# A change to a kernel

A Trainium2 kernel in Tile. Each change is traced through the code before it is run; then its result is given, and at the end why.

## The inputs

From the reference program:

~~~python
D_MODEL = 1024
BATCH = 1
SEQ = 1024
DEPTH = 1
N_MEM = 256
D_MIX = D_MODEL
D_A = D_MIX // 4
D_B = D_MIX // 4
D_C = D_MIX // 2
H_A = 4
H_B = 4
H_C = 4
DH_A = D_A // H_A
DH_B = D_B // H_B
DH_C = D_C // H_C
CHUNK = 128
CONV_B = 31
CONV_C = 4
CONV_F = 3
N_XHEADS = 4
DH_X = D_MODEL // N_XHEADS
D_FF = ((8 * D_MODEL // 3 + 255) // 256) * 256
D_IN = 2 * D_A + 2 * D_B + 2 * D_C + 2 * H_C
RMS_EPS = 1e-6
LN_EPS = 1e-5
kernel_name = "hybrid_gmlp_conformer_mlstm_trunk"
_drawn_inputs = setup_inputs
def setup_inputs(seed: int = 0) -> dict:
    key = jax.random.key(seed)
    ks = iter(jax.random.split(key, 48))
    def nrm(shape, scale):
        return jax.random.normal(next(ks), shape, jnp.float32) * scale
    L = DEPTH
    return {
        "x": nrm((BATCH, SEQ, D_MODEL), 1.0),
        "mem": nrm((BATCH, N_MEM, D_MODEL), 1.0),
        "norm_mix_g": 1.0 + nrm((L, D_MODEL), 0.02),
        "w_in": nrm((L, D_MODEL, D_IN), D_MODEL ** -0.5),
        "b_igate": nrm((L, H_C), 0.1),
        "b_fgate": jax.random.uniform(next(ks), (L, H_C), jnp.float32, 3.0, 6.0),
        "ln_a_g": 1.0 + nrm((L, D_A), 0.02),
        "ln_a_b": nrm((L, D_A), 0.02),
        "w_s": nrm((L, H_A, CHUNK, CHUNK), CHUNK ** -0.5),
        "b_s": 1.0 + nrm((L, H_A, CHUNK), 0.1),
        "conv_b_w": nrm((L, CONV_B, D_B), CONV_B ** -0.5),
        "conv_b_b": nrm((L, D_B), 0.02),
        "gn_b_g": 1.0 + nrm((L, D_B), 0.02),
        "gn_b_b": nrm((L, D_B), 0.02),
        "conv_c_w": nrm((L, CONV_C, D_C), CONV_C ** -0.5),
        "conv_c_b": nrm((L, D_C), 0.02),
        "w_q_c": nrm((L, H_C, DH_C, DH_C), DH_C ** -0.5),
        "w_k_c": nrm((L, H_C, DH_C, DH_C), DH_C ** -0.5),
        "w_v_c": nrm((L, H_C, DH_C, DH_C), DH_C ** -0.5),
        "hn_c_g": 1.0 + nrm((L, D_C), 0.02),
        "skip_c": 1.0 + nrm((L, D_C), 0.02),
        "w_out": nrm((L, D_MIX, D_MODEL), D_MIX ** -0.5),
        "norm_x_g": 1.0 + nrm((L, D_MODEL), 0.02),
        "norm_mem_g": 1.0 + nrm((L, D_MODEL), 0.02),
        "w_xq": nrm((L, D_MODEL, D_MODEL), D_MODEL ** -0.5),
        "w_xkv": nrm((L, D_MODEL, 2 * D_MODEL), D_MODEL ** -0.5),
        "w_xo": nrm((L, D_MODEL, D_MODEL), D_MODEL ** -0.5),
        "norm_ffn_g": 1.0 + nrm((L, D_MODEL), 0.02),
        "w_up": nrm((L, D_MODEL, 2 * D_FF), D_MODEL ** -0.5),
        "conv_f_w": nrm((L, CONV_F, D_FF), CONV_F ** -0.5),
        "conv_f_b": nrm((L, D_FF), 0.02),
        "w_down": nrm((L, D_FF, D_MODEL), D_FF ** -0.5),
        "final_g": 1.0 + nrm((D_MODEL,), 0.02),
    }
def setup_inputs(seed=0):
    import zlib
    import numpy as np
    out = dict(_drawn_inputs(seed))
    spreads = {}
    factors = {'norm_mix_g': 2.946,
     'b_igate': 192.335,
     'ln_a_g': 8.0,
     'ln_a_b': 8.0,
     'conv_b_b': 5.063,
     'gn_b_g': 8.0,
     'gn_b_b': 8.0,
     'conv_c_b': 4.638,
     'hn_c_g': 8.0,
     'skip_c': 8.0,
     'norm_x_g': 8.0,
     'norm_mem_g': 8.0,
     'norm_ffn_g': 13.346,
     'conv_f_b': 16.62,
     'final_g': 20.624}
    for name, (base, spread) in spreads.items():
        noise = np.random.default_rng([zlib.crc32(name.encode()), seed]).standard_normal(out[name].shape)
        drawn = base * np.exp(spread * noise) if base else spread * noise
        out[name] = __import__('jax').numpy.asarray(drawn.astype(out[name].dtype))
    for name, factor in factors.items():
        out[name] = (out[name] * factor).astype(out[name].dtype)
    return out
~~~

## The kernel

This version passes the check below. Parts that the changes do not touch are left out, as marked.

~~~python
from contextlib import ExitStack
import concourse.bass as bass
from concourse import mybir
from concourse.masks import make_identity
F32 = mybir.dt.float32
F32R = mybir.dt.float32r
AF = mybir.ActivationFunctionType
ALU = mybir.AluOpType
AX = mybir.AxisListType
PSUM = bass.MemoryType.PSUM
P = 128
D = 1024
KT = D // P
S = 1024
TN = 512
WARM = 11
TB = 512
NB = S // TB
NM = 256
NCH = S // P
HC = 4
# ... lines 22 to 27 stand in the diff
OUT_A, OUT_B = 6, 2
T4, T2 = 6, 4
YA, YB, YH = 4, 2, 4
SEQ = [("v",), ("gates",), ("conv", 0), ("conv", 1), ("head", 0), ("head", 1), ("out", 0), ("norm", 0),
       ("head", 2), ("u", 0), ("out", 1), ("out", 2), ("u", 1), ("norm", 1), ("head", 3), ("out", 3)]
TILES = dict(conv=lambda j: [4 + j, 6 + j], v=lambda: [2, 3], head=lambda j: [8 + j], out=lambda j: [12 + j],
             u=lambda j: [j])
XLOAD = [2, 3, 5, 7, 8, 9, 10, 11]
C_MIX, C_X, C_MEM, C_FFN, C_FIN = 0, 8, 16, 24, 32
# ... lines 37 to 39 left out
C_CCW = C_GNB + 2
# ... lines 41 to 43 left out
C_CBB = C_SKIP + 4
C_CFW = C_CBB + 2
C_CFB = C_CFW + 3 * NFF
C_GATE = C_CFB + NFF
C_LNG = C_GATE + 8
C_LNB = C_LNG + 2
C_BS = C_LNB + 2
C_BM = C_BS + 256
C_SG = C_BM + 8
C_SN = C_SG + 2
# ... lines 54 to 61 stand in the diff
        i = len(self.made)
        nc = self.nc
        src = self.srcs[i]
# ... lines 65 to 73 stand in the diff
            lo = self.pool.tile([P, 1088], F32R, tag="wlo", name=f"wlo{i}")
        if len(src.shape) == 3:
            parts = [(slice(0, src.shape[1] * src.shape[2]), src)]
        elif i == 0:
            parts = [(slice(0, 512), src[:, 0:512]), (slice(512, 1024), src[:, 512:1024])]
        else:
            parts = [(slice(0, src.shape[1]), src)]
        for j, (s, part) in enumerate(parts):
            dst = raw[:, s]
            if len(src.shape) == 3:
                dst = dst.rearrange("p (x m) -> p x m", x=src.shape[1])
            nc.sync.dma_start(out=dst, in_=part)
            for f in between[j:j + 1]:
                f()
            eng = nc.vector.tensor_copy if i == 0 else nc.scalar.copy
            eng(out=hi[:, s], in_=raw[:, s])
            nc.vector.tensor_tensor(out=lo[:, s], in0=raw[:, s], in1=hi[:, s].bitcast(F32), op=ALU.subtract)
        self.made.append((hi, lo))
    @staticmethod
    def small(src):
        return len(src.shape) == 3
    def fill(self):
        while len(self.made) < len(self.srcs):
            if sum(not self.small(src) for src in self.srcs[self.at:len(self.made)]) > self.ahead:
                break
            self._issue()
    def next(self):
        self.fill()
        self.at += 1
        return self.made[self.at - 1]
def trunk(ctx, tc, a, outT, outN):
    nc = tc.nc
    mm = nc.tensor.matmul
    V, A, G = nc.vector, nc.scalar, nc.gpsimd
# ... lines 108 to 114 stand in the diff
    def acc_ps(name):
        return pacc.tile([P, TB], F32, tag="acc", name=name)
    def ms_ps(name):
        return pms.tile([P, TB], F32, tag="ms", name=name)
    start = ExitStack()
    sp = start.enter_context(tc.tile_pool(name="start", bufs=1))
    cst = const.tile([P, C_ALL], F32, name="cst")
    nc.sync.dma_start(out=cst[:, 0:C_CBW], in_=a["cst"][:, 0:C_CBW])
# ... lines 123 to 134 stand in the diff
        pair = [2 * hd, 2 * hd + 1]
        ksrc = [kvd[4 * hd:4 * hd + 2].rearrange("x p m -> p x m")] + [a["w_xqT"][i] for i in pair]
        vsrc = [kvd[4 * hd + 2:4 * hd + 4].rearrange("x p m -> p x m")] + [a["w_xo"][i] for i in pair]
        if hd == 0:
            wo = [a["w_out"][n] for n in range(8)]
# ... lines 140 to 152 stand in the diff
    def split(hi, lo, src):
        A.copy(out=hi, in_=src)
        V.tensor_tensor(out=lo, in0=src, in1=hi.bitcast(F32), op=ALU.subtract)
    mhl = (sp.tile([P, KT, NM], F32R, name="mhi"), sp.tile([P, KT, NM], F32R, name="mlo"))
    def split_mem(ks):
        for k in ks:
            splitg(mhl[0][:, k], mhl[1][:, k], memT[:, k], col(C_MEM + k))
    def load_mem(k):
        nc.sync.dma_start(out=memT[:, k:k + 2], in_=msrc[:, k:k + 2])
    st.raws, st.nraw = sp, 4
    ones = const.tile([P, P], F32, name="ones")
    V.memset(ones, 1.0)
    ps = ms_ps("warm")
    for i in range(WARM):
        mm(ps[:, 0:P], lhsT=ones, rhs=ones, start=True, stop=True)
    scr = sp.tile([P, 1], F32, name="scr")
    A.activation(out=scr, in_=ones[:, 0:1], func=AF.Identity)
    split_mem(range(0, 2))
    st._issue([lambda: (load_mem(2), split_mem([2, 3])), lambda: (load_mem(4), split_mem([4, 5]))])
    st._issue()
# ... lines 173 to 175 left out
    ident = const.tile([P, P], F32, name="ident")
    make_identity(nc, ident)
    onesr = const.tile([P, P], F32R, name="onesr")
    V.tensor_copy(out=onesr, in_=ones)
    mhalf = const.tile([P, 32], F32, name="mhalf")
    V.memset(mhalf, -0.5)
    def mm3(ps, w, x, ws, xs, first, last):
        mm(ps, lhsT=ws(w[0]), rhs=xs(x[0]), start=first, stop=False)
        mm(ps, lhsT=ws(w[0]), rhs=xs(x[1]), start=False, stop=False)
        mm(ps, lhsT=ws(w[1]), rhs=xs(x[0]), start=False, stop=last)
    def gemm(ps, w, x, ks=range(KT)):
        ks = list(ks)
        for i, k in enumerate(ks):
            mm3(ps, w, x, lambda t: t[:, k * P:(k + 1) * P], lambda t: t[:, k, :], i == 0, i == len(ks) - 1)
    def rstd(dst, src, mul, eps, n, pool):
        t = pool.tile([P, 32], F32, tag="rstd", name="rstd", bufs=2)
        V.tensor_scalar(out=t[:, :n], in0=src, scalar1=mul, scalar2=eps, op0=ALU.mult, op1=ALU.add)
        G.tensor_tensor(out=dst, in0=t[:, :n], in1=mhalf[:, :n], op=ALU.pow)
    def sumsq(acc, src, first, pool, eng=G):
        if first:
            A.activation(out=acc, in_=src, func=AF.Square)
        else:
            n = acc.shape[-1]
            sq = pool.tile([P, TB], F32, tag="sq", name="sq", bufs=2)
            A.activation(out=sq[:, :n], in_=src, func=AF.Square)
            eng.tensor_tensor(out=acc, in0=acc, in1=sq[:, :n], op=ALU.add)
    def rms_tok(rs, acc, nt, pool):
        ps = ms_ps("ssq")
        for t in range(nt):
            mm(ps[:, t:t + 1], lhsT=acc[:, t * P:(t + 1) * P], rhs=ones[:, 0:1], start=True, stop=True)
        rstd(rs, ps[:, 0:nt], 1.0 / D, EPS_RMS, nt, pool)
    def rms_bc(dst, rs, nt, pool, tag="sq"):
        rh = pool.tile([P, 4], F32R, tag="rh", name="rh")
        rl = pool.tile([P, 4], F32, tag="rl", name="rl")
        V.tensor_copy(out=rh[:, 0:nt], in_=rs)
        V.tensor_tensor(out=rl[:, 0:nt], in0=rs, in1=rh[:, 0:nt].bitcast(F32), op=ALU.subtract)
        ps = ms_ps("rsb")
        for i, r in enumerate((rh.bitcast(F32), rl)):
            dg = pool.tile([P, 4, P], F32R, tag=tag, name="dg", bufs=2 if tag == "sq" else T2)
            for t in range(nt):
                V.tensor_scalar(out=dg[:, t], in0=ident, scalar1=r[:, t:t + 1], scalar2=None, op0=ALU.mult)
            mm(ps[:, :nt * P], lhsT=onesr, rhs=dg[:, 0:nt, :].rearrange("p t c -> p (t c)"), start=i == 0, stop=i == 1)
        if dst is None:
            return ps[:, :nt * P]
        A.copy(out=dst, in_=ps[:, :nt * P])
    x = [big.tile([P, KT, TB], F32, tag="b16", name=f"x{b}") for b in range(NB)]
# ... lines 222 to 228 left out
    rsb = const.tile([P, NB, TB], F32, name="rsb")
    hn = [(big.tile([P, KT, TB], F32R, tag="b16", name=f"h1hi{b}"),
           big.tile([P, KT, TB], F32R, tag="b16", name=f"h1lo{b}")) for b in range(NB)]
    sqx = [sp.tile([P, TB], F32, name=f"sqx{b}") for b in range(NB)]
    wait = []
    for n in range(16):
# ... lines 235 to 242 left out
        ps = acc_ps("kv")
        gemm(ps[:, :NM], w, mhl)
        def put(n=n, ps=ps):
            kv = rsb[:, n // 2 % 2, n % 2 * NM:(n % 2 + 1) * NM]
            V.tensor_tensor(out=kv, in0=ps[:, :NM], in1=rsmb, op=ALU.mult)
            nc.scalar.dma_start(out=kvd[4 * (n % 8 // 2) + 2 * (n // 8) + n % 2], in_=kv)
        wait.append(put)
        if n == 1:
            rms_tok(rsm, sqm, 2, sp)
        if n == 2:
            rms_bc(rsmb, rsm, 2, sp)
        if n > 1:
            for f in wait:
                f()
            wait = []
        if n == 12:
            st.raws, st.nraw = wst, 2
        if n - 2 in XLOAD:
            k = XLOAD.index(n - 2)
            for b in range(NB):
                splitg(hn[b][0][:, k], hn[b][1][:, k], x[b][:, k], col(C_MIX + k))
# ... lines 264 to 279 stand in the diff
    V.tensor_scalar(out=cst[:, HALF0:HALF1], in0=cst[:, HALF0:HALF1], scalar1=0.5, scalar2=None, op0=ALU.mult)
    start.close()
    mix = ExitStack()
    mp = mix.enter_context(tc.tile_pool(name="mix", bufs=2))
    def t4(name, bufs=None):
        return mp.tile([P, 1040], F32, tag="t4", name=name, bufs=T4)
    def t2(name):
        return mp.tile([P, TB], F32, tag="t2", name=name, bufs=T2)
    for h in range(4):
        G.affine_select(out=wsT[:, h], in_=wsT[:, h], pattern=[[1, P]], compare_op=ALU.is_ge, fill=0.0,
                        base=0, channel_multiplier=-1)
    y = [big.tile([P, KT, TB], F32, tag="b16", name=f"y{b}") for b in range(NB)]
    def small(name, n, p=P, bufs=1):
        return mp.tile([p, n], F32, name=name, bufs=bufs)
    emt, atok, wg, dec = small("emt", 32), small("atok", 32), small("wg", 32), small("dec", 32)
    mb = small("mb", 64)
    Mb = mp.tile([64, NCH, P], F32R, name="Mb", bufs=1)
    def blockrows(dst, src):
        n = src.shape[0]
        V.tensor_tensor(out=dst, in0=src[:, None, :].to_broadcast([n, NCH, P]),
# ... lines 300 to 304 left out
        A.activation(out=lab, in_=ftok, func=AF.Abs)
        A.activation(out=lab, in_=lab, func=AF.Exp, scale=-1.0)
        A.activation(out=lab, in_=lab, func=AF.Ln, bias=ones[:, 0:1])
        V.tensor_scalar(out=lmn, in0=ftok, scalar1=0.0, scalar2=None, op0=ALU.min)
        V.tensor_tensor(out=lf, in0=lmn, in1=lab, op=ALU.subtract)
        yield
        ps = ms_ps("grow")
# ... lines 312 to 314 left out
        A.copy(out=grow, in_=ps[0:32, 0:256])
        gx = t2("gx")
        bc, ar, cm, Mr = (gx[0:32, i * P:(i + 1) * P] for i in range(4))
        V.tensor_tensor_scan(out=bc, data0=ones[0:32, :], data1=grow[:, P:], initial=0.0, op0=ALU.mult, op1=ALU.add)
        V.tensor_tensor(out=ar, in0=grow[:, 0:P], in1=bc, op=ALU.subtract)
        V.tensor_tensor_scan(out=cm, data0=ar, data1=ar, initial=-3.0e38, op0=ALU.max, op1=ALU.max)
        yield
        ps = ms_ps("r1")
# ... lines 323 to 325 left out
        A.copy(out=r1, in_=ps[0:1, 0:64])
# ... lines 327 to 332 left out
        V.tensor_copy(out=r2[:, 0:32].rearrange("p (h c) -> p h c", c=8)[:, :, 1:8],
                      in_=mnx.rearrange("p (h c) -> p h c", c=8)[:, :, 0:7])
        V.tensor_tensor(out=r2[:, 32:64], in0=r2[:, 0:32], in1=r1[:, 32:64], op=ALU.max)
        yield
        ps = ms_ps("mb")
        mm(ps[:, 0:64], lhsT=ones[0:1, :], rhs=r2, start=True, stop=True)
        A.copy(out=mb, in_=ps[:, 0:64])
        ps = ms_ps("mc")
        mm(ps[0:32, 0:1], lhsT=r2[:, 0:32], rhs=ones[0:1, 0:1], start=True, stop=True)
        mcol = small("mcol", 1, 32)
        A.copy(out=mcol, in_=ps[0:32, 0:1])
        V.tensor_scalar(out=Mr, in0=cm, scalar1=mcol, scalar2=None, op0=ALU.max)
        V.tensor_tensor(out=bc, in0=bc, in1=Mr, op=ALU.add)
        yield
        ps = ms_ps("tk")
        nc.tensor.transpose(ps[:, 0:32], bc, ident[0:32, 0:32])
        nc.tensor.transpose(ps[:, 32:64], ar, ident[0:32, 0:32])
        A.activation(out=emt, in_=ps[:, 0:32], func=AF.Exp, scale=-1.0)
        A.copy(out=atok, in_=ps[:, 32:64])
        V.tensor_tensor(out=wg, in0=atok, in1=mb[:, 32:64], op=ALU.subtract)
        A.activation(out=wg, in_=wg, func=AF.Exp)
        V.tensor_tensor(out=dec, in0=mb[:, 0:32], in1=mb[:, 32:64], op=ALU.subtract)
        A.activation(out=dec, in_=dec, func=AF.Exp)
        Mh = mp.tile([32, P], F32R, tag="mhgh", name="Mh", bufs=1)
        V.tensor_copy(out=Mh, in_=Mr)
        blockrows(Mb[0:32], Mh.bitcast(F32))
        V.tensor_tensor(out=Mr, in0=Mr, in1=Mh.bitcast(F32), op=ALU.subtract)
# ... lines 360 to 381 left out
        V.tensor_tensor(out=dst, in0=ps, in1=rsb[:, b], op=ALU.mult)
    def silu2(dst, u, th):
        V.scalar_tensor_tensor(out=dst, in0=th, scalar=1.0, in1=u, op0=ALU.add, op1=ALU.mult)
    def head(j):
# ... lines 386 to 396 left out
        for b in range(NB):
            u = y[b][:, 4 + j]
            for k in range(4):
                src, wk = xc[:, b * TB + k:b * TB + k + TB], col(C_CCW + 4 * j + k)
# ... lines 401 to 433 left out
        for b in range(NB):
# ... lines 435 to 437 left out
            wi = t2("wi")
            c0 = 1 if b == 0 else 0
            for c in range(c0, 4):
                r = r0 + 4 * b + c
                A.activation(out=wi[:, c * P:(c + 1) * P], in_=ps[:, c * P:(c + 1) * P], func=AF.Exp,
                             bias=mb[:, r:r + 1])
# ... lines 444 to 449 left out
            for c in range(4):
                r = r0 + 4 * b + c
                A.activation(out=wt[:, c * P:(c + 1) * P], in_=ps[:, c * P:(c + 1) * P], func=AF.Exp,
                             bias=atok[:, r:r + 1])
# ... lines 454 to 464 left out
        for g0, g1 in ((0, 3), (3, 6), (6, 8)):
# ... lines 466 to 489 left out
    def head_out(j, oc, oc_evac, num3, mv):
# ... lines 491 to 494 left out
        V.scalar_tensor_tensor(out=dm, in0=den, scalar=-1.0, in1=den, op0=ALU.mult, op1=ALU.max)
        V.tensor_tensor(out=dm, in0=dm, in1=emt[:, r0:r0 + 8], op=ALU.max)
        V.reciprocal(out=dm, in_=dm)
        vr = mp.tile([P, NCH], F32, tag="vr", name="vr")
        V.tensor_tensor(out=vr, in0=mv[:, :, 1], in1=dm, op=ALU.mult)
        V.tensor_tensor(out=vr, in0=vr, in1=dm, op=ALU.mult)
        rr = mp.tile([P, NCH], F32, tag="rr", name="rr")
        rstd(rr, vr, 1.0, EPS_LN, NCH, mp)
        V.tensor_tensor(out=rr, in0=rr, in1=dm, op=ALU.mult)
        mr = mp.tile([P, NCH], F32, tag="mr", name="mr")
        V.scalar_tensor_tensor(out=mr, in0=mv[:, :, 0], scalar=-1.0, in1=rr, op0=ALU.mult, op1=ALU.mult)
        for c in range(NCH):
            A.activation(out=num3[:, c, 0:P], in_=num3[:, c, 0:P], func=AF.Identity, scale=rr[:, c:c + 1],
                         bias=mr[:, c:c + 1])
# ... lines 509 to 522 left out
    gr = small("gr", 16)
# ... lines 524 to 527 left out
        V.tensor_copy(out=geo[:, j, 0:1], in_=col(c0))
        V.tensor_tensor(out=geo[:, j, 1:16], in0=cst[:, c0 + 2:c0 + 31:2], in1=cst[:, c0 + 1:c0 + 31:2], op=ALU.add)
    def cb(name):
        return mp.tile([P, 1056], F32, tag="cb", name=name, bufs=4)
    def pairs(v):
        return v.rearrange("p (m e) -> p m e", e=2)
    def conv_b(j):
        at = cb("a")
        yp = cb("yp")
        X = [yp[:, 0:528], yp[:, 528:1056]]
# ... lines 538 to 550 left out
        bias = col(C_CBB + j)
        u = [pairs(y[b][:, 2 + j]) for b in range(NB)]
        def taps(dst, src, ws, first=None):
# ... lines 554 to 573 left out
    def conv_b_out(j):
        def mean(b):
# ... lines 576 to 579 left out
            sq = mp.tile([P, TB], F32, tag="tb", name="gsq", bufs=1)
# ... lines 581 to 587 left out
        def finish_b():
            for b in range(NB):
                sq = mean(b)
# ... lines 591 to 603 left out
                g = mp.tile([P, 1040], F32R, tag="t4", name="Gb", bufs=T4)[0:16, 0:S]
# ... lines 605 to 620 left out
    def gmlp():
# ... lines 622 to 654 left out
        ps = ms_ps("ws")
# ... lines 656 to 673 left out
        def finish_a():
            for _ in range(YA):
                yield
            for b in range(NB):
# ... lines 678 to 680 left out
    def gmlp_out(j, b, ps):
        t = t2("gl")
        scaled(t, b, ps)
        A.activation(out=t, in_=t, func=AF.Gelu)
        V.tensor_tensor(out=y[b][:, j], in0=t, in1=y[b][:, j], op=ALU.mult)
    made = {}
    def make_head(j):
        made[j] = head(j)
    steps = dict(conv=conv_b, norm=conv_b_out, v=gmlp, gates=lambda: staged(gating()), head=make_head,
                 out=lambda j: head_out(j, *made[j]), u=lambda j: ztile(lambda b, ps: gmlp_out(j, b, ps)))
    for name, *arg in SEQ:
        steps[name](*arg)
# ... lines 693 to 698 stand in the diff
    def new_hl(name, b):
        return (big.tile([P, KT, TB], F32R, tag="b16", name=f"{name}hi{b}"),
                big.tile([P, KT, TB], F32R, tag="b16", name=f"{name}lo{b}"))
    def resid(b, n, ps, s=slice(0, TB)):
        V.tensor_tensor(out=h[b][:, n, s], in0=h[b][:, n, s], in1=ps, op=ALU.add)
    def sq_tile(pool, name):
        return pool.tile([P, TB], F32, tag="sqa", name=name, bufs=2)
    korder = [6, 1, 0, 2, 4, 5, 7, 3]
    rs2 = const.tile([P, NCH], F32, name="rs2")
    rsn = const.tile([P, NCH], F32, name="rsn")
    yhl, h, h2 = [], [], []
    def split_y(b, i):
        k = korder[i]
        split(yhl[b][0][:, k], yhl[b][1][:, k], y[b][:, k])
    def split_h(b, n):
        splitg(h2[b][0][:, n], h2[b][1][:, n], h[b][:, n], col(C_X + n))
    def make_A(hd):
        kT = st.next()
        At = (ap.tile([P, KT, NM], F32R, tag="Ahi", name=f"Ahi{hd}", bufs=1),
# ... lines 718 to 720 left out
            ps = ms_ps("A")
# ... lines 722 to 728 left out
    def make_B(hd):
# ... lines 730 to 732 left out
        pss = [ms_ps("B0"), ms_ps("B1"), acc_ps("B2"), acc_ps("B3")]
# ... lines 734 to 739 left out
        for i, ps in enumerate(pss):
# ... lines 741 to 748 left out
    h.append(big.tile([P, KT, TB], F32, tag="b16", name="h0"))
# ... lines 750 to 753 left out
        V.tensor_scalar(out=rsn[:, bs], in0=rs2[:, bs], scalar1=-1.0 / 16, scalar2=None, op0=ALU.mult)
        V.tensor_scalar(out=rs2[:, bs], in0=rs2[:, bs], scalar1=1.0 / 16, scalar2=None, op0=ALU.mult)
    sq2 = []
    for b in range(NB):
# ... lines 758 to 778 left out
        if b == 0:
            h.append(big.tile([P, KT, TB], F32, tag="b16", name="h1"))
    for n in range(KT):
        split_h(1, n)
    pending = []
    def catch_up():
        todo, pending[:] = pending[:], []
        for f in todo:
            f()
    def scores(b, At, hook=None):
        pT = (ap.tile([P, 2, TB], F32R, tag="phi", name="phi"), ap.tile([P, 2, TB], F32R, tag="plo", name="plo"))
        pt = []
        for t2 in range(2):
# ... lines 792 to 806 left out
            for i in range(2):
                tt = 4 * b + 2 * t2 + i
                A.activation(out=pr[:, i], in_=ps3[:, i], func=AF.Exp, scale=rs2[:, tt:tt + 1], bias=mx[:, i:i + 1],
                             accum_out=sm[:, i:i + 1])
# ... lines 811 to 825 left out
    def att_out(b, Bt, pT, last=None, hook=None):
        for n in range(KT):
            if n in (1, 7):
                catch_up()
            if n == 5 and hook is not None:
                hook()
            ps = acc_ps("ao")
            for m in range(2):
                mm3(ps, Bt, pT, lambda t: t[:, m, n * P:(n + 1) * P], lambda t: t[:, m, :], m == 0, m == 1)
            resid(b, n, ps)
            if last is not None:
                last(b, n)
    pT = [scores(0, At), scores(1, At, lambda: scales2(1, sq2[1]))]
    for hd in range(1, NXH):
        An = make_A(hd)
        catch_up()
        npT = []
        for b in range(NB):
            att_out(b, Bt, pT[b])
# ... lines 845 to 984 stand in the diff
    f = {k: np.asarray(v) for k, v in inp.items()}
    o = {}
    def cols(v):
        return v.reshape(-1, P).T
    def ntiles(w):
        k, n = w.shape
        return np.ascontiguousarray(w.reshape(k // P, P, n // P, P).transpose(2, 1, 0, 3)).reshape(n // P, P, k)
    def full(v):
        return np.broadcast_to(v, (P,) + v.shape).reshape(P, -1)
    o["xT"] = np.ascontiguousarray(f["x"][0].T)
    o["memT"] = np.ascontiguousarray(f["mem"][0].T)
    w_in = f["w_in"][0]
    o["w_in"] = ntiles(w_in[:, :2048])
    vg = np.concatenate([w_in[:, 256:512], w_in[:, 2048:2056]], 1)
    o["w_vg"] = np.ascontiguousarray(vg.reshape(2, 4, P, 264).transpose(0, 2, 1, 3)).reshape(2, P, 1056)
    o["w_out"] = ntiles(f["w_out"][0])
    o["w_xkv"] = ntiles(f["w_xkv"][0])
    o["w_up"] = ntiles(f["w_up"][0])
# ... lines 1003 to 1008 stand in the diff
    gates = np.concatenate([f["b_igate"][0], f["b_fgate"][0]])
    parts = [
        cols(f["norm_mix_g"][0]), cols(f["norm_x_g"][0]), cols(f["norm_mem_g"][0]), cols(f["norm_ffn_g"][0]),
        cols(f["final_g"]),
        f["conv_b_w"][0].reshape(31, 2, P).transpose(2, 1, 0).reshape(P, 62),
        cols(f["gn_b_g"][0]), cols(f["gn_b_b"][0]),
        f["conv_c_w"][0].reshape(4, 4, P).transpose(2, 1, 0).reshape(P, 16),
        cols(f["conv_c_b"][0]), cols(f["hn_c_g"][0]), cols(f["skip_c"][0]), cols(f["conv_b_b"][0]),
        f["conv_f_w"][0].reshape(3, NFF, P).transpose(2, 1, 0).reshape(P, 3 * NFF),
        cols(f["conv_f_b"][0]),
        full(gates), cols(f["ln_a_g"][0]), cols(f["ln_a_b"][0]),
        np.repeat(f["b_s"][0].reshape(2, 2, P), 64, axis=1).transpose(1, 0, 2).reshape(P, 256),
    ]
    r = np.arange(P)
    parts += [np.equal.outer(r % 8, np.arange(8)), np.equal.outer(r // 8, np.arange(2)),
              -1 * np.equal.outer(r // 8 % 4, np.arange(4))]
    parts = [np.asarray(v, np.float32) for v in parts]
    o["gfin"] = np.ascontiguousarray(full(f["final_g"]))
    o["cst"] = np.ascontiguousarray(np.concatenate(parts, axis=1))
    return o
def kernel(**inputs):
# ... lines 1030 to 1038 left out
    outN = nc.dram_tensor("outN", (TN, D), F32, kind="ExternalOutput").ap()
# ... lines 1040 to 1045 left out
~~~

## The check

Each version is built for the chip and then run in the instruction-level simulator with its race detector on. The run must end, and the outputs must be finite and agree with the reference within bounds. A version can fail by a data race, a semaphore race, a deadlock, NaN or inf, wrong values, a read of memory that it has not written, or a refusal by the build. The simulator fills memory that was never written with NaN and refuses most reads of bytes that still belong to an earlier tile. Tile gives a tile its slot at its first write; tiles of one tag take their slots in the order in which the code first writes them, while other ready work may be reordered; a deadlock over slots is found when the kernel is built.

## Change 1, to the kernel above

~~~diff
--- before.py
+++ after.py
@@ -22,6 +22,8 @@
 NXH = 4
 FF = 2816
 NFF = FF // P
+NCK = 2
+NST = 8 * NCK
 EPS_RMS = 1e-6
 EPS_LN = 1e-5
 LATER = 400
@@ -54,8 +56,8 @@
 C_ALL = C_SN + 4
 HALF0, HALF1 = C_CBW, C_CBB
 class Stream:
-    def __init__(self, nc, pool, tail, srcs, ahead):
-        self.nc, self.pool, self.tail, self.srcs, self.ahead = nc, pool, tail, srcs, ahead
+    def __init__(self, nc, pool, srcs, ahead):
+        self.nc, self.pool, self.srcs, self.ahead = nc, pool, srcs, ahead
         self.made, self.at = [], 0
         self.raws, self.nraw = pool, 2
     def _issue(self, between=()):
@@ -65,9 +67,6 @@
         raw = self.raws.tile([P, 1056], F32, tag="raw", name=f"raw{i}", bufs=self.nraw)
         if self.small(src):
             both = self.side.tile([P, 2, 512], F32R, tag="side", name=f"w{i}", bufs=1)
-            hi, lo = both[:, 0], both[:, 1]
-        elif i >= len(self.srcs) - 2:
-            both = self.tail.tile([P, 2, 1024], F32R, tag="b16", name=f"w{i}")
             hi, lo = both[:, 0], both[:, 1]
         else:
             hi = self.pool.tile([P, 1088], F32R, tag="whi", name=f"whi{i}")
@@ -108,7 +107,10 @@
     const = ctx.enter_context(tc.tile_pool(name="const", bufs=1))
     const.tile([P, 24], F32, name="pad")
     big = ctx.enter_context(tc.tile_pool(name="big", bufs=6))
-    wst = ctx.enter_context(tc.tile_pool(name="wst", bufs=3))
+    wstack = ExitStack()
+    wst = wstack.enter_context(tc.tile_pool(name="wst", bufs=3))
+    mixc = ExitStack()
+    mconst = mixc.enter_context(tc.tile_pool(name="mconst", bufs=1))
     pacc = ctx.enter_context(tc.tile_pool(name="pacc", bufs=4, space=PSUM))
     pms = ctx.enter_context(tc.tile_pool(name="pms", bufs=4, space=PSUM))
     dram = ctx.enter_context(tc.tile_pool(name="dram", bufs=1, space=bass.MemoryType.DRAM))
@@ -123,12 +125,11 @@
     memT = sp.tile([P, KT, NM], F32, name="memT")
     msrc = a["memT"].rearrange("(k p) m -> p k m", p=P)
     nc.sync.dma_start(out=memT[:, 0:2], in_=msrc[:, 0:2])
-    wsT = const.tile([P, 4, P], F32, name="wsT")
+    wsT = mconst.tile([P, 4, P], F32, name="wsT")
     def col(c):
         return cst[:, c:c + 1]
     kvd = dram.tile([16, P, NM], F32, name="kvd")
     zorder = [n for name, *arg in SEQ if name in TILES for n in TILES[name](*arg)]
-    ngr = NFF // 2
     srcs = [a["w_xkv"][n] for n in range(16)]
     srcs += [a["w_in"][n] if n not in (2, 3) else a["w_vg"][n - 2] for n in zorder]
     for hd in range(NXH):
@@ -140,13 +141,7 @@
             srcs += wo[:OUT_A] + ksrc + wo[OUT_A:] + wo[:OUT_B] + vsrc + wo[OUT_B:]
         else:
             srcs += ksrc + vsrc
-    for g in range(ngr + 1):
-        if g < ngr:
-            for f in (2 * g, 2 * g + 1):
-                srcs += [a["w_up"][f], a["w_up"][NFF + f]]
-        if g > 0:
-            srcs += [a["w_down"][f] for f in (2 * g - 2, 2 * g - 1)]
-    st = Stream(nc, wst, big, srcs, 2)
+    st = Stream(nc, wst, srcs, 2)
     def splitg(hi, lo, src, g):
         A.activation(out=hi, in_=src, func=AF.Identity, scale=g)
         V.scalar_tensor_tensor(out=lo, in0=src, scalar=g, in1=hi.bitcast(F32), op0=ALU.mult, op1=ALU.subtract)
@@ -264,16 +259,16 @@
                 sumsq(sqx[b], x[b][:, k], k == 0, sp)
     for b in range(NB):
         rms_tok(rs1[:, 4 * b:4 * b + 4], sqx[b], 4, sp)
-    blk64 = const.tile([P, P], F32, name="blk64")
+    blk64 = mconst.tile([P, P], F32, name="blk64")
     V.memset(blk64, 0.0)
     V.memset(blk64[0:64, 0:64], 1.0 / 64)
     V.memset(blk64[64:128, 64:128], 1.0 / 64)
     bm = cst[0:32, C_BM:C_BM + 8]
-    selg = const.tile([16, P], F32R, name="selg")
+    selg = mconst.tile([16, P], F32R, name="selg")
     for g in range(2):
         V.tensor_scalar(out=selg[:, 64 * g:64 * g + 64], in0=ones[0:16, 0:64], scalar1=cst[0:16, C_SG + g:C_SG + g + 1],
                         scalar2=None, op0=ALU.mult)
-    seln = const.tile([64, 4, P], F32R, name="seln")
+    seln = mconst.tile([64, 4, P], F32R, name="seln")
     for h in range(4):
         V.tensor_scalar(out=seln[:, h], in0=ones[0:64, :], scalar1=cst[0:64, C_SN + h:C_SN + h + 1], scalar2=None,
                         op0=ALU.mult)
@@ -693,6 +688,7 @@
     while deferred:
         flush()
     mix.close()
+    mixc.close()
     att = ExitStack()
     ap = att.enter_context(tc.tile_pool(name="att", bufs=2))
     st.side = ap
@@ -845,140 +841,358 @@
             npT.append(scores(b, An))
         Bt = make_B(hd)
         pT = npT
-    h3, sq3 = [], []
+    hd = [[dram.tile([P, TB], F32, name=f"hd{b}{n}") for n in range(KT)] for b in range(NB)]
+    sq3 = [rsb[:, b] for b in range(NB)]
     rs3 = const.tile([P, NCH], F32, name="rs3")
     def scales3(b, pool, queue):
         bs = slice(4 * b, 4 * b + 4)
         rms_tok(rs3[:, bs], sq3[b], 4, pool)
         queue.append(lambda: rms_bc(rsb[:, b], rs3[:, bs], 4, pool))
     def last(b, n):
-        splitg(h3[b][0][:, n], h3[b][1][:, n], h[b][:, n], col(C_FFN + n))
+        nc.sync.dma_start(out=hd[b][n], in_=h[b][:, n])
         sumsq(sq3[b], h[b][:, n], n == 0, ap)
     for b in range(NB):
-        h3.append(new_hl("h3", b))
-        sq3.append(rsb[:, b])
         att_out(b, Bt, pT[b], last, (lambda: scales3(0, ap, pending)) if b == 1 else None)
     catch_up()
+    scales3(1, ap, pending)
+    catch_up()
     att.close()
+    wstack.close()
     ffn = ExitStack()
+    opx = ffn.enter_context(tc.tile_pool(name="opx", bufs=1))
     fp = ffn.enter_context(tc.tile_pool(name="ffn", bufs=2))
     rs4 = const.tile([P, 4], F32, name="rs4")
-    def down(ws, gt):
-        for b in range(NB):
-            for n in range(KT):
-                ps = acc_ps("d")
-                for i, w in enumerate(ws):
-                    mm3(ps, w, gt, lambda t: t[:, n * P:(n + 1) * P], lambda t: t[:, i, b * TB:(b + 1) * TB],
-                        i == 0, i == 1)
-                resid(b, n, ps)
-        take_up()
-        take_up()
-    def down_last(ws, gts):
-        sqa = sq_tile(fp, "sqf")
+    HB = TB
+    W2 = dict(P1=("A", 0), P2=("A", 1), P6=("S", 0), P5=("S", 1), P7=("R", 0), P3=("R", 1), P4=("Z", 0))
+    BANK = dict(P1="X", P2="X", P6="Y", P7="Y", P4="Y", P5="Z", P3="Z")
+    def op_tile(name, extra=False):
+        t = (opx if extra else big).tile([P, 2, 4, HB], F32R, tag="x16" if extra else "b16", name=name)
+        return t[:, 0], t[:, 1]
+    def fill_op(op, src, k0=0, k1=4):
+        A.copy(out=op[0][:, k0:k1], in_=src)
+        V.tensor_tensor(out=op[1][:, k0:k1], in0=src, in1=op[0][:, k0:k1].bitcast(F32), op=ALU.subtract)
+    class Unit:
+        def __init__(self, name, load, take):
+            self.name, self.load, self.take = name, load, take
+            self.w, self.ps = {}, {}
+        def fetch(self):
+            self.raw = [fp.tile([P, 2, HB], F32, tag="raw", name=f"r{self.name}{i}", bufs=3) for i in range(2)]
+            for i in range(2):
+                self.load(i, self.raw[i])
+        def part(self, key, src, n):
+            t = fp.tile([P, 2, n, HB], F32R, tag=f"w{n}", name=f"w{key}{self.name}", bufs=4 if n == 2 else 1)
+            A.copy(out=t[:, 0], in_=src)
+            V.tensor_tensor(out=t[:, 1], in0=src, in1=t[:, 0].bitcast(F32), op=ALU.subtract)
+            self.w[key] = t
+        def prep_a(self):
+            self.part("A", self.raw[0], 2)
+        def prep_s(self):
+            r, v = self.raw
+            s = fp.tile([P, 2, HB], F32, tag="s", name="s")
+            V.tensor_tensor(out=s[:, 1], in0=v[:, 0], in1=v[:, 1], op=ALU.add)
+            V.tensor_tensor(out=s[:, 0], in0=s[:, 1], in1=r[:, 0], op=ALU.subtract)
+            self.part("S", s, 2)
+            self.s = s
+        def prep_r(self):
+            r, v = self.raw
+            s = fp.tile([P, 2, HB], F32, tag="s", name="s")
+            V.tensor_tensor(out=s[:, 0], in0=r[:, 0], in1=v[:, 0], op=ALU.subtract)
+            V.tensor_tensor(out=s[:, 1], in0=r[:, 1], in1=self.s[:, 0], op=ALU.subtract)
+            self.part("R", s, 2)
+        def prep_z(self):
+            self.part("Z", self.raw[1][:, 1:2], 1)
+        def prod(self, p, op):
+            bank = BANK[p]
+            first = p in ("P1", "P6", "P5")
+            if first:
+                self.ps[bank] = ms_ps(f"{bank}{self.name}") if bank == "Z" else acc_ps(f"{bank}{self.name}")
+            ps = self.ps[bank]
+            key, i = W2[p]
+            w = self.w[key][:, :, i]
+            n = op[0].shape[1]
+            for k in range(n):
+                for j, (wi, xi) in enumerate(((0, 0), (0, 1), (1, 0))):
+                    mm(ps, lhsT=w[:, wi, k * P:(k + 1) * P], rhs=op[xi][:, k], start=first and k == 0 and j == 0,
+                       stop=k == n - 1 and j == 2, skip_group_check=True)
+            self.take(self, p)
+    def u_tile(name):
+        return fp.tile([P, HB], F32, tag="u", name=name, bufs=4)
+    def sums(u, p, c11, c12, c21, c22):
+        ps = u.ps[BANK[p]]
+        if p == "P1":
+            u.p1 = u_tile("p1")
+            A.copy(out=u.p1, in_=ps)
+        elif p == "P6":
+            u.u2 = u_tile("u2")
+            V.tensor_tensor(out=u.u2, in0=u.p1, in1=ps, op=ALU.add)
+        elif p == "P7":
+            u.u3 = u_tile("u3")
+            V.tensor_tensor(out=u.u3, in0=u.p1, in1=ps, op=ALU.add)
+            V.tensor_tensor(out=c22(), in0=u.u3, in1=u.ps["Z"], op=ALU.add)
+        elif p == "P2" and c11 is not None:
+            A.copy(out=c11(), in_=ps)
+        elif p == "P4":
+            V.tensor_tensor(out=c21(), in0=u.p1, in1=ps, op=ALU.add)
+        elif p == "P3":
+            V.tensor_tensor(out=c12(), in0=u.u2, in1=ps, op=ALU.add)
+    ORDER = ["P1", "P6", "P5", "P7", "P2", "P4", "P3"]
+    ups = ExitStack()
+    up = ups.enter_context(tc.tile_pool(name="up", bufs=2))
+    gp = up.tile([P, 2 + S], F32, name="gp", bufs=1)
+    G.memset(gp[:, 0:2], 0.0)
+    gd = [{p: dram.tile([P, 4, HB], F32, name=f"gd{c}{p}") for p in ORDER} for c in range(NCK)]
+    gr = [dram.tile([P, S], F32, name=f"gr{f}") for f in range(NST, NFF)]
+    gate = {}
+    def glu(f):
+        cv = up.tile([P, S], F32, tag="cv", name="cv")
+        A.activation(out=cv, in_=gp[:, 0:S], func=AF.Identity, scale=col(C_CFW + 3 * f), bias=col(C_CFB + f))
+        for k in (1, 2):
+            V.scalar_tensor_tensor(out=cv, in0=gp[:, k:k + S], scalar=col(C_CFW + 3 * f + k), in1=cv,
+                                   op0=ALU.mult, op1=ALU.add)
+        A.activation(out=cv, in_=cv, func=AF.Gelu)
+        V.tensor_tensor(out=cv, in0=cv, in1=gate[f], op=ALU.mult)
+        if f >= NST:
+            nc.sync.dma_start(out=gr[f - NST], in_=cv)
+            return
+        gate[f] = cv
+        if f % 2 == 1:
+            c, m = f // 8, f % 8 // 2
+            b11, b12 = gate[f - 1][:, 0:HB], gate[f - 1][:, HB:]
+            b21, b22 = cv[:, 0:HB], cv[:, HB:]
+            def put(p, t):
+                nc.sync.dma_start(out=gd[c][p][:, m], in_=t)
+            def t_tile(name):
+                return up.tile([P, HB], F32, tag="t", name=name, bufs=3)
+            put("P1", b11)
+            put("P2", b21)
+            put("P3", b22)
+            t1, t2 = t_tile("t1"), t_tile("t2")
+            V.tensor_tensor(out=t1, in0=b12, in1=b11, op=ALU.subtract)
+            V.tensor_tensor(out=t2, in0=b22, in1=t1, op=ALU.subtract)
+            put("P5", t1)
+            put("P6", t2)
+            t4 = t_tile("t4")
+            V.tensor_tensor(out=t4, in0=b21, in1=t2, op=ALU.subtract)
+            put("P4", t4)
+            t3 = t_tile("t3")
+            V.tensor_tensor(out=t3, in0=b22, in1=b12, op=ALU.subtract)
+            put("P7", t3)
+    def up_unit(f):
+        def load(i, raw):
+            nc.sync.dma_start(out=raw.rearrange("p a b -> p (a b)"), in_=a["w_up"][f + i * NFF])
+        def val():
+            if f not in gate:
+                gate[f] = up.tile([P, S], F32, tag="val", name="val", bufs=1)
+            return gate[f]
+        def take(u, p):
+            sums(u, p, None if f == 1 else lambda: gp[:, 2:2 + HB], lambda: gp[:, 2 + HB:2 + S], lambda: val()[:, 0:HB],
+                 lambda: val()[:, HB:S])
+            if p == "P3":
+                glu(f)
+        return Unit(f"u{f}", load, take)
+    units = [up_unit(f) for f in range(NFF)]
+    def norm(b, n):
+        V.scalar_tensor_tensor(out=h[b][:, n], in0=h[b][:, n], scalar=col(C_FFN + n), in1=rsb[:, b],
+                               op0=ALU.mult, op1=ALU.mult)
+    def tsub(out, x, y):
+        V.tensor_tensor(out=out, in0=x, in1=y, op=ALU.subtract)
+    ops = {}
+    units[0].fetch()
+    units[0].prep_a()
+    units[0].prep_s()
+    units[0].prep_r()
+    units[0].prep_z()
+    units[1].fetch()
+    units[1].prep_a()
+    halves = ((0, 2), (2, 4))
+    lo4, hi4 = slice(0, 4), slice(4, 8)
+    ops["P1"], ops["P2"] = op_tile("oB11"), op_tile("oB21")
+    for q, p in ((0, "P1"), (4, "P2")):
+        for k0, k1 in halves:
+            for n in range(q + k0, q + k1):
+                norm(0, n)
+            fill_op(ops[p], h[0][:, q + k0:q + k1], k0, k1)
+    for p in ("P1", "P2"):
+        for u in units[0:2]:
+            u.prod(p, ops[p])
+    ops["P5"] = op_tile("oT1")
+    for k0, k1 in halves:
+        for n in range(k0, k1):
+            norm(1, n)
+        tsub(h[0][:, k0:k1], h[1][:, k0:k1], h[0][:, k0:k1])
+        fill_op(ops["P5"], h[0][:, k0:k1], k0, k1)
+    units[1].prep_s()
+    for u in units[0:2]:
+        u.prod("P5", ops["P5"])
+    ops["P3"], ops["P6"] = op_tile("oB22"), op_tile("oT2", True)
+    for k0, k1 in halves:
+        for n in range(4 + k0, 4 + k1):
+            norm(1, n)
+        fill_op(ops["P3"], h[1][:, 4 + k0:4 + k1], k0, k1)
+        tsub(h[1][:, k0:k1], h[1][:, 4 + k0:4 + k1], h[1][:, k0:k1])
+        tsub(h[1][:, 4 + k0:4 + k1], h[1][:, 4 + k0:4 + k1], h[0][:, k0:k1])
+        fill_op(ops["P6"], h[1][:, 4 + k0:4 + k1], k0, k1)
+    t4s = []
+    for k0, k1 in halves:
+        t4 = up.tile([P, 2, HB], F32, tag="cv", name="t4")
+        tsub(t4, h[0][:, 4 + k0:4 + k1], h[1][:, 4 + k0:4 + k1])
+        t4s.append(t4)
+    ops["P7"] = op_tile("oT3")
+    for k0, k1 in halves:
+        fill_op(ops["P7"], h[1][:, k0:k1], k0, k1)
+    ops["P4"] = op_tile("oT4")
+    for (k0, k1), t4 in zip(halves, t4s):
+        fill_op(ops["P4"], t4, k0, k1)
+    u0, u1 = units[0:2]
+    u0.prod("P6", ops["P6"])
+    u1.prep_r()
+    u0.prod("P7", ops["P7"])
+    u1.prep_z()
+    units[2].fetch()
+    units[2].prep_a()
+    u0.prod("P4", ops["P4"])
+    u1.prod("P6", ops["P6"])
+    u0.prod("P3", ops["P3"])
+    A.copy(out=gp[:, 2:2 + HB], in_=u1.ps["X"])
+    units[2].prep_s()
+    u1.prod("P7", ops["P7"])
+    units[2].prep_r()
+    units[2].prep_z()
+    u1.prod("P4", ops["P4"])
+    u1.prod("P3", ops["P3"])
+    def run(u, nxt, ops, hooks={}):
+        for p in ORDER:
+            u.prod(p, ops[p])
+            if nxt is not None:
+                if p == "P1":
+                    nxt.fetch()
+                    nxt.prep_a()
+                elif p == "P5":
+                    nxt.prep_s()
+                elif p == "P2":
+                    nxt.prep_r()
+                elif p == "P4":
+                    nxt.prep_z()
+            if p in hooks:
+                hooks[p]()
+    def down_unit(c, j):
+        def load(i, raw):
+            nc.sync.dma_start(out=raw.rearrange("p a b -> p (a b)"), in_=a["w_dn"][c, j + 4 * i])
+        def take(u, p):
+            made = {}
+            def out(b, n):
+                def f():
+                    made[b, n] = dn.tile([P, HB], F32, tag="c", name="c", bufs=3)
+                    return made[b, n]
+                return f
+            sums(u, p, out(0, j), out(1, j), out(0, j + 4), out(1, j + 4))
+            for (b, n), t in made.items():
+                G.dma_start(out=hd[b][n], in_=t, accum_op=ALU.add)
+        return Unit(f"d{c}{j}", load, take)
+    dunits = [down_unit(c, j) for c in range(NCK) for j in range(4)]
+    for f in range(2, NFF):
+        run(units[f], units[f + 1] if f + 1 < NFF else dunits[0], ops)
+    ups.close()
+    dns = ExitStack()
+    dn = dns.enter_context(tc.tile_pool(name="dn", bufs=2))
+    def next_op(c, p, extra):
+        raw = dn.tile([P, 4, HB], F32, tag="braw", name="braw")
+        nc.sync.dma_start(out=raw, in_=gd[c][p])
+        op = op_tile(f"g{c}{p}", extra)
+        fill_op(op, raw)
+        return op
+    for c in range(NCK):
+        ops = {p: next_op(c, p, p == "P6") for p in ORDER}
+        for j in range(4):
+            i = 4 * c + j
+            run(dunits[i], dunits[i + 1] if i + 1 < len(dunits) else None, ops)
+    dns.close()
+    fin = ExitStack()
+    fe = fin.enter_context(tc.tile_pool(name="fin", bufs=2))
+    ws, gts = [], []
+    NR = NFF - NST
+    for i in range(NR):
+        if i % 2 == 0:
+            gts.append(big.tile([P, 2, 2, S], F32R, tag="b16", name="gt"))
+        raw = fp.tile([P, 2, HB], F32, tag="raw", name="rw", bufs=3)
+        w1 = raw.rearrange("p a b -> p (a b)")
+        nc.sync.dma_start(out=w1, in_=a["w_down"][NST + i])
+        t = (fe if i >= 4 else fp).tile([P, 2, 2, HB], F32R, tag="w2", name="wf", bufs=2 if i >= 4 else 4)
+        w = t.rearrange("p a b c -> p a (b c)")
+        A.copy(out=w[:, 0], in_=w1)
+        V.tensor_tensor(out=w[:, 1], in0=w1, in1=w[:, 0].bitcast(F32), op=ALU.subtract)
+        ws.append((w[:, 0], w[:, 1]))
+        raw = fp.tile([P, 2, HB], F32, tag="raw", name="rg", bufs=3)
+        g1 = raw.rearrange("p a b -> p (a b)")
+        nc.sync.dma_start(out=g1, in_=gr[i])
+        gt = gts[-1]
+        A.copy(out=gt[:, 0, i % 2], in_=g1)
+        V.tensor_tensor(out=gt[:, 1, i % 2], in0=g1, in1=gt[:, 0, i % 2].bitcast(F32), op=ALU.subtract)
+    gts = [(g[:, 0], g[:, 1]) for g in gts]
+    h = [big.tile([P, KT, TB], F32, tag="b16", name=f"hf{b}") for b in range(NB)]
+    for b in range(NB):
         for n in range(KT):
-            ps = acc_ps("d")
-            for i, w in enumerate(ws):
-                mm3(ps, w, gts[i // 2], lambda t: t[:, n * P:(n + 1) * P], lambda t: t[:, i % 2, 0:TB], i == 0, i == 3)
-            resid(0, n, ps)
-            sumsq(sqa, h[0][:, n], n == 0, fp)
-        gfin = fp.tile([P, 2 + S], F32, tag="gp", name="gfin")[:, 0:D]
-        nc.sync.dma_start(out=gfin, in_=a["gfin"])
-        ht = big.tile([P, 4, D], F32, tag="b16", name="ht")
-        later.append(lambda: finish(sqa))
-        for i in range(4):
-            for f in range(2):
-                ps = ms_ps("ht")
-                for c in range(4):
-                    nc.tensor.transpose(ps[:, c * P:(c + 1) * P], h[1][:, 4 * f + c, i * P:(i + 1) * P], ident)
-                A.copy(out=ht[:, i, f * TB:(f + 1) * TB], in_=ps)
-        for i in range(4):
-            t = TB + i * P
-            ss = fp.tile([P, 5], F32, tag="ss", name="ss")
-            cuts = [0, 512, 1024] if i < 3 else [0, 512, 768, 1024]
-            for f, (f0, f1) in enumerate(zip(cuts, cuts[1:])):
-                ps = acc_ps("dn")[:, 0:f1 - f0]
-                for j, w in enumerate(ws):
-                    mm3(ps, gts[j // 2], w, lambda v: v[:, j % 2, t:t + P], lambda v: v[:, f0:f1], j == 0, j == 3)
-                hs = ht[:, i, f0:f1]
-                V.tensor_tensor(out=hs, in0=hs, in1=ps, op=ALU.add)
-                sq = fp.tile([P, TB], F32, tag="sq", name="sq", bufs=2)
-                A.activation(out=sq[:, 0:f1 - f0], in_=hs, func=AF.Square, accum_out=ss[:, f:f + 1])
-                V.tensor_scalar(out=ss[:, 3:4], in0=ss[:, f:f + 1], scalar1=1.0 / D,
-                                scalar2=EPS_RMS if f == 0 else ss[:, 3:4], op0=ALU.mult, op1=ALU.add)
-                if f == 0:
-                    V.tensor_tensor(out=hs, in0=hs, in1=gfin[:, f0:f1], op=ALU.mult)
-                take_up()
-            G.tensor_tensor(out=ss[:, 4:5], in0=ss[:, 3:4], in1=mhalf[:, 0:1], op=ALU.pow)
-            h0, h1 = ht[:, i, 0:TB], ht[:, i, TB:D]
-            A.activation(out=h0, in_=h0, func=AF.Copy, scale=ss[:, 4:5])
-            nc.sync.dma_start(out=outN[i * P:(i + 1) * P, 0:TB], in_=h0)
-            V.scalar_tensor_tensor(out=h1, in0=h1, scalar=ss[:, 4:5], in1=gfin[:, TB:D], op0=ALU.mult, op1=ALU.mult)
-            nc.sync.dma_start(out=outN[i * P:(i + 1) * P, TB:D], in_=h1)
+            nc.sync.dma_start(out=h[b][:, n], in_=hd[b][n])
+    later = []
+    def take_up():
+        todo, later[:] = later[:], []
+        for f in todo:
+            f()
     def finish(sqa):
-        rms_tok(rs4, sqa, 4, fp)
+        rms_tok(rs4, sqa, 4, fe)
         o = big.tile([P, KT, TB], F32, tag="b16", name="o")
         def write():
-            ps = rms_bc(None, rs4, 4, fp)
+            ps = rms_bc(None, rs4, 4, fe)
             for n in range(KT):
                 V.scalar_tensor_tensor(out=o[:, n], in0=h[0][:, n], scalar=col(C_FIN + n), in1=ps,
                                        op0=ALU.mult, op1=ALU.mult)
                 nc.sync.dma_start(out=outT[n * P:(n + 1) * P], in_=o[:, n])
         later.append(write)
-    later = []
-    def take_up():
-        todo, later[:] = later[:], []
-        for f in todo:
-            f()
-    def up(g):
-        gt = (fp.tile([P, 2, S], F32R, tag="ghi", name="ghi"), fp.tile([P, 2, S], F32R, tag="glo", name="glo"))
-        for i in range(2):
-            f = 2 * g + i
-            gp = fp.tile([P, 2 + S], F32, tag="gp", name="gp")
-            G.memset(gp[:, 0:2], 0.0)
-            cv = fp.tile([P, S], F32, tag="cv", name="cv")
-            wg_, wv = st.next(), None
-            def gate(b):
-                ps = acc_ps("ug")
-                gemm(ps, wg_, h3[b])
-                take_up()
-                V.tensor_tensor(out=gp[:, 2 + b * TB:2 + (b + 1) * TB], in0=ps, in1=rsb[:, b], op=ALU.mult)
-                cb = cv[:, b * TB:(b + 1) * TB]
-                for k in range(3):
-                    src, wk = gp[:, b * TB + k:b * TB + k + TB], col(C_CFW + 3 * f + k)
-                    if k == 0:
-                        V.tensor_scalar(out=cb, in0=src, scalar1=wk, scalar2=col(C_CFB + f), op0=ALU.mult, op1=ALU.add)
-                    else:
-                        V.scalar_tensor_tensor(out=cb, in0=src, scalar=wk, in1=cb, op0=ALU.mult, op1=ALU.add)
-                A.activation(out=cb, in_=cb, func=AF.Gelu)
-                V.tensor_tensor(out=cb, in0=cb, in1=rsb[:, b], op=ALU.mult)
-            def value(b):
-                cb = cv[:, b * TB:(b + 1) * TB]
-                ps = acc_ps("uv")
-                gemm(ps, wv, h3[b])
-                take_up()
-                V.tensor_tensor(out=cb, in0=ps, in1=cb, op=ALU.mult)
-                split(gt[0][:, i, b * TB:(b + 1) * TB], gt[1][:, i, b * TB:(b + 1) * TB], cb)
-            gate(0)
+    sqa = fe.tile([P, TB], F32, name="sqf", bufs=1)
+    for q in range(2):
+        pss = [(acc_ps if n % 2 else ms_ps)("d") for n in range(4)]
+        for i, w in enumerate(ws):
+            for n in range(4):
+                m = 4 * q + n
+                mm3(pss[n], w, gts[i // 2], lambda t: t[:, m * P:(m + 1) * P], lambda t: t[:, i % 2, 0:TB],
+                    i == 0, i == NR - 1)
+        for n in range(4):
+            resid(0, 4 * q + n, pss[n])
+            sumsq(sqa, h[0][:, 4 * q + n], q + n == 0, fe)
+    gfin = fp.tile([P, 2, HB], F32, tag="raw", name="gfin", bufs=3).rearrange("p a b -> p (a b)")
+    nc.sync.dma_start(out=gfin, in_=a["gfin"])
+    ht = opx.tile([P, 4, D], F32, tag="x16", name="ht")
+    later.append(lambda: finish(sqa))
+    for i in range(4):
+        for f in range(2):
+            ps = ms_ps("ht")
+            for c in range(4):
+                nc.tensor.transpose(ps[:, c * P:(c + 1) * P], h[1][:, 4 * f + c, i * P:(i + 1) * P], ident)
+            A.copy(out=ht[:, i, f * TB:(f + 1) * TB], in_=ps)
+    for i in range(4):
+        t = TB + i * P
+        ss = fe.tile([P, 5], F32, tag="ss", name="ss")
+        cuts = [0, 512, 1024] if i < 3 else [0, 512, 768, 1024]
+        for f, (f0, f1) in enumerate(zip(cuts, cuts[1:])):
+            ps = acc_ps("dn")[:, 0:f1 - f0]
+            for j, w in enumerate(ws):
+                mm3(ps, gts[j // 2], w, lambda v: v[:, j % 2, t:t + P], lambda v: v[:, f0:f1], j == 0, j == NR - 1)
+            hs = ht[:, i, f0:f1]
+            V.tensor_tensor(out=hs, in0=hs, in1=ps, op=ALU.add)
+            sq = u_tile("sqn")
+            A.activation(out=sq[:, 0:f1 - f0], in_=hs, func=AF.Square, accum_out=ss[:, f:f + 1])
+            V.tensor_scalar(out=ss[:, 3:4], in0=ss[:, f:f + 1], scalar1=1.0 / D,
+                            scalar2=EPS_RMS if f == 0 else ss[:, 3:4], op0=ALU.mult, op1=ALU.add)
             if f == 0:
-                wv = st.next()
-                value(0)
-                gate(1)
-            else:
-                gate(1)
-                wv = st.next()
-                value(0)
-            value(1)
-        return gt
-    later.append(lambda: scales3(1, fp, later))
-    prev = None
-    for g in range(ngr):
-        gt = up(g)
-        if g == ngr - 1:
-            ws = [st.next() for _ in range(2)]
-            down_last(ws + [st.next() for _ in range(2)], [prev, gt])
-        elif prev is not None:
-            down([st.next() for _ in range(2)], prev)
-        prev = gt
+                V.tensor_tensor(out=hs, in0=hs, in1=gfin[:, f0:f1], op=ALU.mult)
+            take_up()
+        G.tensor_tensor(out=ss[:, 4:5], in0=ss[:, 3:4], in1=mhalf[:, 0:1], op=ALU.pow)
+        h0, h1 = ht[:, i, 0:TB], ht[:, i, TB:D]
+        A.activation(out=h0, in_=h0, func=AF.Copy, scale=ss[:, 4:5])
+        nc.sync.dma_start(out=outN[i * P:(i + 1) * P, 0:TB], in_=h0)
+        V.scalar_tensor_tensor(out=h1, in0=h1, scalar=ss[:, 4:5], in1=gfin[:, TB:D], op0=ALU.mult, op1=ALU.mult)
+        nc.sync.dma_start(out=outN[i * P:(i + 1) * P, TB:D], in_=h1)
+    fin.close()
     ffn.close()
 def lay_out(inp):
     import numpy as np
@@ -1003,6 +1217,8 @@
     o["w_xqT"] = np.ascontiguousarray(f["w_xq"][0].T).reshape(8, P, D)
     o["w_xo"] = np.ascontiguousarray(f["w_xo"][0]).reshape(8, P, D)
     o["w_down"] = np.ascontiguousarray(f["w_down"][0]).reshape(NFF, P, D)
+    o["w_dn"] = np.ascontiguousarray(
+        f["w_down"][0][:NST * P].reshape(NCK, 4, 2, P, KT, P).transpose(0, 4, 3, 2, 1, 5)).reshape(NCK, KT, P, D)
     o["w_qkv"] = np.ascontiguousarray(
         np.stack([f["w_q_c"][0].transpose(0, 2, 1), f["w_k_c"][0].transpose(0, 2, 1), f["w_v_c"][0]], 2))
     o["w_sT"] = np.ascontiguousarray(f["w_s"][0].transpose(2, 0, 1))
~~~

### Trace

1. Hunks in order.
- Constants `NCK = 2`, `NST = 16`.
- `Stream` loses `tail`, and the last-two-sources branch goes.
- `wst` moves to `wstack`; `mconst` takes `wsT`, `blk64`, `selg`, `seln`.
- `srcs` loses `w_up`/`w_down`.
- `mixc.close()` follows `mix.close()`.
- After attention: DRAM tiles `hd`, `gd`, `gr`; pools `opx`, `fp`, `up`, `dn`, `fe`; PSUM tiles X, Y (`pacc`) and Z (`pms`), each holding several products.
- The FFN becomes seven-product block multiplication, with accumulating DMAs into `hd` and a six-tile remainder.
- `lay_out` gains `w_dn`.

2. Is the algebra right? A11, A12 are `raw[0][:,0]`, `raw[0][:,1]`; A21, A22 are in `raw[1]`. `prep_s` gives S1=A21+A22 and S2=S1-A11. `prep_r` gives S3=A11-A21 and S4=A12-S2. `W2` maps P6=S2, P5=S1, P7=S3, P3=S4, P4=A22. Right sides: T1=B12-B11, T2=B22-T1, T3=B22-B12, T4=B21-T2. Then C11=P1+P2 (X), C12=P1+P6+P5+P3 (`u2` plus Z), C21=P1+P6+P7+P4 (`p1` plus Y), C22=P1+P6+P7+P5 (`u3` plus Z). Every line of `sums` gives these signs.

3. Are partial sums read at the right moment? In `ORDER`, Z holds only P5 when P7 computes `u3` + Z, and P3 joins Z later. Y is read after P6, P7 and P4 in turn. X is copied to `p1` before P2. `first` is true for P1, P6, P5 at k=0, j=0, so the clear of has-written bits comes once per bank, and the Trainium skill (PSUM page) states that later matmuls without the flag add where the bit is set. No other group opens in those banks, since live tiles never share one. Each `sums` instruction has one PSUM input.

4. In-place operand build. `norm` scales h0[0:8] and fills P1 and P2. Then `tsub(h[0][:, k0:k1], ...)` makes T1 over B11, after P1's fill read it. P3 is filled from B22; then h1[0:4] becomes T3, and h1[4:8] becomes T2 using T1 in h0[0:4]. T4 reads h0[4:8], still B21. The order holds in both halves.

5. Slots of `b16`, six. h0 and h1 plus oB11, oB21, oT1, oB22 fill six once the h2 tiles are released; oT2 goes to `opx`. oT3 needs a seventh slot. The last read of h0 is the T4 subtraction, issued before oT3's fill. oT4 then needs h1's slot; its last reads are oT3's fills, also before. The T4 values wait in the two `cv` slots. No cycle.

6. Could `w1` with one slot deadlock? `u1.prep_z()` stands before `u0.prod("P4", ...)`, the last reader of u0's Z tile. The write of Z1 waits for that product. The product needs Z0, `ops["P4"]` and bank Y after the vector read at P7; none depends on Z1. P4 is therefore ready work that goes first. `units[2].prep_z()` before `u1.prod("P4", ...)` repeats this shape, with the same answer. In `run`, `prep_z` follows P4.

7. `w2` with four slots. At start A0, S0, R0, A1; S1 follows both units' P1 and P2, so A0 is free. R1 follows u0's P6, so S0 is free. A2 can use A1's slot, or R0's after u0's P3, which does not wait on A2. In `run`, S of the next unit comes after P5, when the present S is finished; R comes after P2, when A is finished. `raw` has three slots: u0's pair is finished before u1's fetch, and later fetches follow the same rule. `u` has four: p1 of both, u2 and u3 of u0; u1's u2 takes a slot of a finished u3.

8. PSUM count: X0, X1, Y0, Y1 fill `pacc`; Z0, Z1 use two of `pms`. `A.copy(out=gp[:, 2:2 + HB], in_=u1.ps["X"])` stands after u0's P3, so `glu(0)` has read `gp` first. Bytes 0:2 are from `G.memset`. `val` (one slot) is first written at P7, after the prior `glu`.

9. Layout of the down product. f = 8c + 2m + e. `w_dn` transposes to (c, n, p, e, m, q), so `raw[:, e]` holds m by 128. `glu` uses f-1 (e=0) as B11/B12 and f as B21/B22 and writes `gd[c][p][:, m]`, m 0 to 3. First f=1: c=0, m=0; last f=15: c=1, m=3. These agree. Output blocks n=j and j+4 match `out`.

10. Accumulation in DRAM. `last` stores h by `nc.sync`, then `G.dma_start(..., accum_op=ALU.add)` runs twice per (b, n), for c=0 and c=1. The Trainium skill (DMA page) says accumulate needs the GpSimd queue and that nothing orders it against other accesses except a semaphore wait. `hd` entries are tiles, separately named, so Tile's access history places waits for store, add, add, load. `norm` overwriting h after the store is covered likewise.

11. SBUF in bytes, first FFN phase. Printed const: 2048 (cst, 506 floats padded) + 96 + 1536 + 128 + 4096 + 128, plus `rs1` 32: 8064. big 98304; opx 16384. fp: 12288 + 32768 + 4096 + 8192 + 8192 = 65536. up: 4128 + 8192 + 4096 + 6144 = 22560. Total 210848 against about 212800. dn is 22528. fe: w2 16384, sqf 2048, sq 4096, about 450 small: near 22980, total near 211270. It fits by about 1.5 KB, though unprinted const tiles could eat into that.

12. Pool nesting. mix closes, then mconst; att opens and closes above wst; then `wstack` closes. SBUF order is last in, first out. PSUM and DRAM pools opened between lie in other spaces. `mconst` tiles serve only the mixer, on printed lines.

13. The tail. NR=6: three gts, two hf and `o` fill the six b16 slots; `ht` uses `opx`. Four weights sit in `fp` `w2`, two in `fe`. `resid` reads the rebound `h`, loaded from `hd`. `q + n == 0` starts `sqa` once. Rebound names `gr`, `t4`, `up`, `hd` have no later users of the old meaning.

14. `scales3(1, ap, pending)` then `catch_up()` completes `rsb[:, 1]` before `norm(1, ...)`. Hi/lo splitting remains on both operands of each product, so the extra additions should cost little precision.

15. No fault was followed to an end. The riskiest access is the accumulating DMA into `hd`, closed by tile-tracked `hd[b][n]`; the tight space total is the next risk. The forecast is a pass.

Verdict before the run: it passes the check (chance of passing: 77 in 100).

### Result

The version passed the check. It also gave the right result on a Trainium2 chip.

## Why change 1 passed

A near version deadlocked:

~~~text
DeadlockException: Deadlock detected!
Tile wZu1_6331 (needed by I-6332, InstTensorCopy from kernel.py::884) is waiting for a slot of tag 'w1' of pool 'ffn' (bufs=1); all of that tag's slots are held by wZu0_6120.
Tile u3_6327 (needed by I-6328, InstTensorTensor from kernel.py::930) is waiting for a slot of tag 'u' of pool 'ffn' (bufs=4); all of that tag's slots are held by p1_6161, p1_6176, u2_6292, u2_6313.
Tile ru31_6467 (needed by I-6469, InstDMACopy from kernel.py::982) is waiting for a slot of tag 'raw' of pool 'ffn' (bufs=3); all of that tag's slots are held by ru11_6124, ru21_6335, ru30_6466.
[cut]
~~~

From that version to this one:

~~~diff
--- before.py
+++ after.py
@@ -930,5 +930,5 @@
             V.tensor_tensor(out=u.u3, in0=u.p1, in1=ps, op=ALU.add)
             V.tensor_tensor(out=c22(), in0=u.u3, in1=u.ps["Z"], op=ALU.add)
-        elif p == "P2":
+        elif p == "P2" and c11 is not None:
             A.copy(out=c11(), in_=ps)
         elif p == "P4":
@@ -986,5 +986,5 @@
             return gate[f]
         def take(u, p):
-            sums(u, p, lambda: gp[:, 2:2 + HB], lambda: gp[:, 2 + HB:2 + S], lambda: val()[:, 0:HB],
+            sums(u, p, None if f == 1 else lambda: gp[:, 2:2 + HB], lambda: gp[:, 2 + HB:2 + S], lambda: val()[:, 0:HB],
                  lambda: val()[:, HB:S])
             if p == "P3":
@@ -1047,5 +1047,4 @@
     u0.prod("P6", ops["P6"])
     u1.prep_r()
-    u1.prod("P6", ops["P6"])
     u0.prod("P7", ops["P7"])
     u1.prep_z()
@@ -1053,7 +1052,9 @@
     units[2].prep_a()
     u0.prod("P4", ops["P4"])
+    u1.prod("P6", ops["P6"])
     u0.prod("P3", ops["P3"])
+    A.copy(out=gp[:, 2:2 + HB], in_=u1.ps["X"])
+    units[2].prep_s()
     u1.prod("P7", ops["P7"])
-    units[2].prep_s()
     units[2].prep_r()
     units[2].prep_z()
~~~

The place that could break is the tag `u` of pool `ffn`: `bufs=4`, with `p1` held until `P4` and `u2` until `P3`. In the passing order, both `p1` tiles and u0's `u2` take three slots, and `u0.prod("P7", ...)` writes `u3` into the fourth. `u3` is finished once the C22 sum has read it, and `u0.prod("P4", ...)` ends u0's `p1`. Only then does `u1.prod("P6", ops["P6"])` write its `u2`, so a slot is free.

The near version issued u1's P6 before u0's P7. The message lists the four holders, `p1_6161, p1_6176, u2_6292, u2_6313`, with `u3_6327` waiting. u0's P4 accumulates into bank Y and must follow the read of Y that forms `u3`. u0's P3 accumulates into bank Z and must follow the C22 sum, which reads Z and `u3`. P4 and P3 would free u0's two tiles, and both wait on `u3`, so the cycle closes.

The `w1` line is downstream: `wZu0_6120` is released by u0's P4, which cannot run. The `raw` line likewise: `ru11_6124` is held because u1's `prep_z` waits for `w1`.

The deciding rule, from the code and the message, is that tiles of one tag take slots in the order of their first writes, and here that order must let u0's `u3` in before u1's `u2`.

The trace in hindsight. The unit in step 8 is wrong, since its "Bytes 0:2" are columns 0:2 of `gp`, two F32 elements. Step 7 decided it: "p1 of both, u2 and u3 of u0; u1's u2 takes a slot of a finished u3", which recounts to four holders in four slots. Step 6 rightly found that the one-slot `w1` closes no cycle by itself, since u0's P4 does not need Z1. Step 8's `gp` copy does follow `glu(0)`.

The byte sums recount: 210848 in the first phase, and 188288 plus 22976 for the tail, 211264. Step 11 left unprinted const tiles open; the result settles that the build fits. Step 15 named the accumulating DMA as riskiest, though the near version broke at the slots of step 7. The chip run, not the simulator, speaks for the chip.

To carry over. When products of two units are interleaved over one small tag, list the live tiles of that tag at each first write in code order, and check that the operation which frees a slot does not itself wait for the tile that needs one.
